# A change to a kernel

A Trainium2 kernel in raw Bass. Each change is traced through the code before it is run; then its result is given, and at the end why.

## The inputs

From the reference program:

~~~python
D_MODEL = 1024
BATCH = 1
SEQ = 512
DEPTH = 1
BLOCK = 128
EPS = 1e-6
MLA_HEADS = 8
MLA_NOPE = 64
MLA_ROPE = 32
MLA_V = 64
MLA_KV_RANK = 256
ROPE_THETA = 10000.0
DIL_PATTERNS = ((128, 1), (512, 4), (2048, 16))
N_DIL_GROUPS = 3
DIL_HEADS = 8
DIL_HEAD_DIM = 64
N_EXPERT_GROUPS = 4
EXPERTS_PER_GROUP = 8
N_EXPERTS = N_EXPERT_GROUPS * EXPERTS_PER_GROUP
TOP_K_EXPERT = 2
D_FF_EXPERT = 256
MLA_Q_COLS = MLA_HEADS * (MLA_NOPE + MLA_ROPE)
DIL_COLS = 3 * N_DIL_GROUPS * DIL_HEADS * DIL_HEAD_DIM
GATE_COLS = 2 * D_MODEL
IN_COLS = MLA_Q_COLS + MLA_KV_RANK + MLA_ROPE + DIL_COLS + GATE_COLS
DEPTH_2 = 2
HEAD_DIM = 64
MOBA_HEADS = 8
SB_HEADS = 8
MOBA_WIDTH = MOBA_HEADS * HEAD_DIM
SB_WIDTH = SB_HEADS * HEAD_DIM
ATTN_IN = 3 * (MOBA_WIDTH + SB_WIDTH)
ATTN_OUT = MOBA_WIDTH + SB_WIDTH
MOBA_BLOCK = 256
MOBA_TOPK = 3
MOBA_Q_CHUNK = 32
SB_Q_BLOCK = 128
ROPE_THETA_2 = 500000.0
ROPE_DIMS = HEAD_DIM // 4
GDN_HEADS = 8
GDN_HEAD_DIM = 128
GDN_CONV = 4
def setup_inputs(seed=0):
    out = dict(first_inputs(seed))
    for name, value in second_inputs(seed + 1).items():
        if name != "x":
            out[name + "_2"] = value
    return out
def setup_inputs(seed=0):
    import zlib
    import numpy as np
    out = dict(_drawn_inputs(seed))
    spreads = {}
    factors = {'norm_attn': 4.388,
     'b_gate': 8.0,
     'norm_ckv': 5.895,
     'q_norm_mla': 8.0,
     'k_norm_mla': 8.0,
     'q_norm_dil': 8.0,
     'k_norm_dil': 5.146,
     'b_router_group': 59.16,
     'b_router_expert': 21.522,
     'norm_mix_g_2': 3.19,
     'norm_ffn_g_2': 13.592,
     'gdn_norm_g_2': 26.694,
     'norm_ffn': 5.57}
    for name, (base, spread) in spreads.items():
        noise = np.random.default_rng([zlib.crc32(name.encode()), seed]).standard_normal(out[name].shape)
        drawn = base * np.exp(spread * noise) if base else spread * noise
        out[name] = jnp.asarray(drawn.astype(out[name].dtype))
    for name, factor in factors.items():
        out[name] = (out[name] * factor).astype(out[name].dtype)
    return out
~~~

## The kernel

This version passes the check below. Parts that the changes do not touch are left out, as marked.

~~~python
from contextlib import ExitStack
import numpy as np
import concourse.bass as bass
from concourse import mybir
F32 = mybir.dt.float32
F32R = mybir.dt.float32r
I32 = mybir.dt.int32
U32 = mybir.dt.uint32
ALU = mybir.AluOpType
ACT = mybir.ActivationFunctionType
AX = mybir.AxisListType
P = 128
S = 512
# ... lines 14 to 24 left out
NE = N_GRP * PER_GRP
FF = 256
CAP = 64
NPAIR = NE // 2 + 8
# ... lines 29 to 32 left out
GD = 128
CONV = 4
CHUNK = 64
# ... lines 36 to 44 left out
def constants():
    r = np.arange(P)
    part, col = r[:, None], r[None, :]
# ... lines 48 to 60 left out
    half, half2 = ROPE // 2, ROPE2 // 2
    f1 = np.float32(10000.0) ** (-np.arange(half, dtype=np.float32) / np.float32(half))
    f2 = np.float32(500000.0) ** (-np.arange(half2, dtype=np.float32) * np.float32(2.0) / np.float32(ROPE2))
    parts = {
# ... lines 65 to 77 left out
        "block": np.tile(np.arange(NPAIR), (P, 1)),
# ... lines 79 to 85 left out
    at, n, out = {}, 0, []
    for name, a in parts.items():
        a = np.asarray(a, np.float32)
        at[name] = (n, a.shape[1])
# ... lines 90 to 93 left out
    out, at = {}, 0
# ... lines 95 to 103 left out
    def __init__(self, k, engine, name, staged=True):
        self.k, self.engine, self.n, self.base = k, engine, 0, 0
# ... lines 106 to 112 left out
    def at(self, i):
        return self.sem, self.base + i
# ... lines 115 to 226 left out
        self.bank = [ctx.enter_context(nc.psum_tensor(f"bank{i}", [P, 512], F32)) for i in range(8)]
# ... lines 228 to 233 left out
        self.cols = self.sb("cols", [P, sum(n for _, n in COLS.values())])
# ... lines 235 to 259 left out
        for engine in (nc.tensor, nc.scalar, nc.vector, nc.gpsimd):
# ... lines 261 to 264 left out
    def pair(self, name, n):
        return self.sb(name + "_hi", [P, n, S], F32R), self.sb(name + "_lo", [P, n, S], F32R)
# ... lines 267 to 269 left out
    def const(self, name, rows=P):
# ... lines 271 to 281 left out
    both = (k.mixed[:, row:row + 4, :].rearrange("p a t -> p (a t)"), k.arena[:, 0:4 * S])
    return [both[i // 2][:, i % 2 * H * P:(i % 2 + 1) * H * P].rearrange("p (h t) -> p h t", h=H) for i in range(NT)]
EVEN, ODD = (slice(0, HD), slice(0, H, 2)), (slice(HD, P), slice(1, H, 2))
# ... lines 285 to 327 left out
def block_lo_dve(k, b):
    dve = k.nc.vector
    dve.wait_ge(*b.hi_ready)
    dve.tensor_tensor(b.lo, b.chunk.w, b.hi.bitcast(F32), ALU.subtract).then_inc(*k.block_lo.one())
    b.ready = k.block_lo.last()
    b.chunk.freed = [b.ready]
def block_lo_pool(k, b):
    pool = k.nc.gpsimd
    pool.wait_ge(*b.hi_ready)
    pool.tensor_tensor(b.lo, b.chunk.w, b.hi.bitcast(F32), ALU.subtract).then_inc(*k.early_lo.one())
# ... lines 338 to 349 left out
        mm = block_rows_pe(k, b, kk, bank, tokens, b.k0 + kk == KD - 1)
# ... lines 351 to 381 left out
        for x, bank in ((u, banks[0]), (v, banks[1])):
# ... lines 383 to 387 left out
        for x, bank in ((u, banks[0]), (v, banks[1])):
# ... lines 389 to 403 left out
        mm = pe.matmul(bank[:], u.hi[:, kk, :], act[1][:, kk, :], start=False, stop=kk == KD - 1)
    mm.then_inc(*k.product.one())
def split_product_pe(k, u, act, bank, first=True, last=True, rows=None):
# ... lines 407 to 413 left out
        mm = pe.matmul(bank[:], u.lo[:, kk, :], act[0][:, kk, :], start=False, stop=last and kk == u.kt - 1)
# ... lines 415 to 484 left out
        mm = pe.matmul(k.bank[5][:, i:i + 1], k.scr[11 + (KD - 1) % 2][:, i * P:(i + 1) * P], k.const("ones")[:, 0:1],
                       start=False, stop=True, skip_group_check=True)
# ... lines 487 to 494 left out
        mm = pe.matmul(k.bank[7][:, i * P:(i + 1) * P], k.roots[:, i:i + 1].to_broadcast([P, P]), k.const("ident"),
                       start=True, stop=True)
# ... lines 497 to 590 left out
def lead_split_dve(k, lead, n):
    dve, u = k.nc.vector, lead.units[n]
    dve.wait_ge(*u.high)
    dve.tensor_tensor(u.lo[:], u.chunk.w, u.hi[:].bitcast(F32), ALU.subtract).then_inc(*k.lead_rest.one())
    u.low = k.lead_rest.last()
    u.chunk.freed.append(u.low)
def lead_split_pool(k, lead, n):
    pool, u = k.nc.gpsimd, lead.units[n]
    pool.wait_ge(*u.high)
    pool.tensor_tensor(u.lo[:], u.chunk.w, u.hi[:].bitcast(F32), ALU.subtract).then_inc(*k.lead_rest_pool.one())
# ... lines 601 to 613 left out
    for half, dst in ((0, out), (4, other)):
# ... lines 615 to 627 left out
    pairs = list(zip(lead.units[0:2], banks))
# ... lines 629 to 631 left out
        for x, bank in pairs:
# ... lines 633 to 637 left out
        for x, bank in pairs:
# ... lines 639 to 650 left out
        mm = pe.matmul(k.bank[5][:, 8 + n:9 + n], lead.sums[n][:, 0:P], k.const("ones")[:, 0:1], start=True, stop=True)
# ... lines 652 to 678 left out
        mm = pe.matmul(bank[:], u.hi[:, kk, :], act[1][:, kk, :], start=False, stop=kk == KD - 1)
# ... lines 680 to 696 left out
def head_square_act(k, t, src, heads, width, ready):
# ... lines 698 to 701 left out
    act.activation(heads_of(k.scr[t % 3][:, 0:heads * width], heads), src, ACT.Square).then_inc(*k.squared.one())
# ... lines 703 to 712 left out
def head_scale_dve(k, t, src, heads, width, out, factor=None):
# ... lines 714 to 723 left out
    dve.tensor_tensor(out, src, ss.unsqueeze(2).to_broadcast([P, heads, width]), ALU.mult).then_inc(*k.normed.one())
# ... lines 725 to 790 left out
    at = slice(i * P, (i + 1) * P)
    k.nc.scalar.copy(pair[0][:, 0:4, at], k.mixed[:, 0:4, at]).then_inc(*k.shifted.one())
def split_tile_dve(k, pair, i):
    at = slice(i * P, (i + 1) * P)
    k.nc.vector.tensor_tensor(pair[1][:, 0:4, at], k.mixed[:, 0:4, at], pair[0][:, 0:4, at].bitcast(F32), ALU.subtract
                              ).then_inc(*k.scaled.one())
def heads_attention_act(k, jobs, pair=None):
# ... lines 798 to 824 left out
def heads_attention_dve(k, jobs, out, pair=None):
# ... lines 826 to 936 left out
        self.layer, self.c, self.acc, self.half = layer, c, acc, None
# ... lines 938 to 954 left out
        rows = KD // 2 if p.half else KD
# ... lines 956 to 987 left out
    p.half = k.mod_half.last()
# ... lines 989 to 997 left out
        done = k.dve_step if kk < KD - 1 else k.mod_summed
# ... lines 999 to 1010 left out
        mm = pe.matmul(k.bank[7][:, p.c * n + j:p.c * n + j + 1], acc[:, j * P:(j + 1) * P],
                       k.const("ones")[:, 0:1], start=True, stop=True)
# ... lines 1013 to 1018 left out
def modulation_end_dve(k, layer, done=None):
# ... lines 1020 to 1039 left out
def setup_pool(k):
    pool, io = k.nc.gpsimd, k.io
    pool.dma_start(k.cols[:], io["cols"]).then_inc(k.parameters_in, 16)
# ... lines 1043 to 1066 left out
    k.rows = k.sb("rows", [P, sum(n for _, n in ROWS.values())])
# ... lines 1068 to 1107 left out
        for f, (turn, add) in enumerate(((0.0, 0.0), (0.25, two_pi / 4))):
# ... lines 1109 to 1154 left out
def dilated_project_act(k, g, blocks, queries, kt, v):
    act = k.nc.scalar
    for t in range(48 + 1):
# ... lines 1158 to 1169 left out
        if n is not None and n < 8:
# ... lines 1171 to 1173 left out
            if part == 0:
                rows, heads = EVEN
                act.activation(queries[i][rows, heads, :], src[rows, :, :], ACT.Identity, scale=gain[rows, :])
                rows, heads = ODD
# ... lines 1178 to 1265 left out
        mm = pe.transpose(k.bank[3][0:DIL_H, i * P:(i + 1) * P], coef[:, i * DIL_H:(i + 1) * DIL_H], k.const("ident"))
# ... lines 1267 to 1269 left out
        at = (2 * NT + i) * DIL_H
        mm = pe.matmul(k.bank[2][:, at:at + DIL_H], t8[:, 2, i * P:(i + 1) * P], eye, start=True, stop=True)
# ... lines 1272 to 1281 left out
        bank = k.bank[(0, 1, 3, 4)[i]]
# ... lines 1283 to 1300 left out
def combine_dve(k, outs, t8, e, coef):
    dve = k.nc.vector
    n = NT * DIL_H
    low, part = k.scr[11][:, 0:n], k.scr[12][:, 0:GROUPS * n]
# ... lines 1305 to 1314 left out
    dve.tensor_tensor(e3[:, 0, :], low, m0, ALU.subtract).then_inc(*k.reduced.one())
# ... lines 1316 to 1378 left out
    half = ROPE // 2
# ... lines 1380 to 1504 left out
def mla_keys_pool(k, krope):
    pool = k.nc.gpsimd
    half = ROPE // 2
# ... lines 1508 to 1518 left out
    pool.tensor_tensor(t1, view(0), view(1), ALU.subtract).then_inc(*k.pool_step.one())
# ... lines 1520 to 1584 left out
def add_residual_dve(k, bank, j, gate, halved=None):
# ... lines 1586 to 1605 left out
def branch_lo_dve(k, branch, n):
    dve = k.nc.vector
    for r in range(BRANCH):
        dve.wait_ge(*k.shifted.at(BRANCH * n + r + 1))
        dve.tensor_tensor(branch[1][:, r, :], k.mixed[:, BRANCH * n + r, :], branch[0][:, r, :].bitcast(F32),
                          ALU.subtract).then_inc(*k.scaled.one())
# ... lines 1612 to 1685 left out
def merge(k, back):
# ... lines 1687 to 1689 left out
    chunks = []
# ... lines 1691 to 1704 left out
        self.pair, self.j, self.slot, self.units, self.wait_out = pair, j, slot, units, wait_out
def swiglu_pe(k, steps, h, hid, mod, lead, following):
    pe = k.nc.tensor
    pairs = outs = 0
    for s, st in enumerate(steps):
        if st.pair:
# ... lines 1711 to 1714 left out
            elif pairs == (1 if lead else 0):
# ... lines 1716 to 1720 left out
        else:
# ... lines 1722 to 1728 left out
            for n, u in enumerate(st.units):
# ... lines 1730 to 1738 left out
def swiglu_act(k, steps, hid, lead, following):
    act = k.nc.scalar
    pairs = 0
    for s in range(len(steps)):
# ... lines 1743 to 1746 left out
        elif following and s + 2 == len(steps):
# ... lines 1748 to 1768 left out
def swiglu_dve(k, steps, hid, gate, mod, lead, following, modulated):
    dve = k.nc.vector
    pairs = outs = 0
    for s in range(len(steps)):
# ... lines 1773 to 1776 left out
        st = steps[s]
        if st.pair:
# ... lines 1779 to 1795 left out
            dve.tensor_tensor(hid[1][:, st.slot, :], g[:], hid[0][:, st.slot, :].bitcast(F32), ALU.subtract
# ... lines 1797 to 1841 left out
def swiglu(k, plan, gain, shift, lead=None, following=None):
# ... lines 1843 to 1855 left out
    swiglu_pe(k, steps, h, hid, {s + 2: p for s, p in enumerate(pieces)}, lead, following)
# ... lines 1857 to 1859 left out
    swiglu_dve(k, steps, hid, lambda j: k.mod[:, layer, 5, j:j + 1], dict(enumerate(pieces)), lead, following,
# ... lines 1861 to 1875 left out
        i, half = n // 2, n % 2
# ... lines 1877 to 1885 left out
        i, half = n // 2, n % 2
# ... lines 1887 to 1889 left out
def router_pe(k, r):
# ... lines 1891 to 1895 left out
        mm = pe.matmul(k.bank[3][0:nl, :], k.router[:, kk, :], k.hT[:, kk, :], start=kk == 0, stop=kk == KD - 1)
# ... lines 1897 to 1900 left out
        mm = pe.transpose(k.bank[4][:, i * nl:(i + 1) * nl], k.scr[8][0:nl, i * P:(i + 1) * P],
                          k.const("ident", nl)[:, 0:nl])
# ... lines 1903 to 1908 left out
        mm = pe.matmul(tally[0:NE, 0:1], r.both[:, i, :], k.const("ones")[:, 0:1], start=i == 0, stop=i == NT - 1)
    mm.then_inc(*k.scored.one())
    mm = pe.matmul(rank[:, 0:NT * NE], k.const("before"), r.both.rearrange("p t e -> p (t e)"), start=True, stop=False,
                   skip_group_check=True)
    for j in range(NT - 1):
        later = rank[:, (j + 1) * NE:NT * NE].rearrange("p (t e) -> p t e", e=NE)
        mm = pe.matmul(later, k.const("ones"), r.both[:, j:j + 1, :].to_broadcast([P, NT - 1 - j, NE]), start=False,
                       stop=j == NT - 2, skip_group_check=True)
    mm.then_inc(*k.finished.one())
    pe.wait_ge(*k.reduced.at(1))
    before = k.const("before", NE)[:, 0:NE]
    nblk = r.blocks[0:NE, 1:2]
    pe.matmul(tally[0:NE, 1:2], before, nblk, start=True, stop=False)
    pe.matmul(tally[0:NE, 1:2], k.const("ident", NE)[:, 0:NE], nblk, start=False, stop=True)
    pe.matmul(tally[:, 2:2 + NE], nblk.to_broadcast([NE, P]), before, start=True, stop=True
# ... lines 1924 to 1929 left out
        mm = pe.matmul(k.bank[7][:, 0:NPAIR], r.in_slot[:, n, :], r.in_tile[:, n, :], start=n == 0, stop=n == 2 * NT - 1)
# ... lines 1931 to 1941 left out
def router_dve(k, r):
# ... lines 1943 to 1963 left out
    dve.tensor_tensor(g8[:, :, 0:N_GRP], g8[:, :, 0:N_GRP], top[:, :, 0:1].to_broadcast([P, NT, N_GRP]), ALU.subtract
# ... lines 1965 to 1986 left out
    dve.tensor_tensor(stat[:, 2, :], top[:, :, 1], top[:, :, 0], ALU.subtract).then_inc(*k.inverted.one())
# ... lines 1988 to 2005 left out
    cnt, nblk, end, per = r.blocks[0:NE, 0:1], r.blocks[0:NE, 1:2], r.blocks[0:NE, 2:3], r.blocks[0:NE, 4:11]
# ... lines 2007 to 2019 left out
    dve.tensor_copy(end, tally[0:NE, 1:2]).then_inc(*step.one())
    dve.wait_ge(*step.last())
    dve.tensor_scalar(r.blocks[0:NE, 11:11 + NOVER], k.const("block", NE)[:, 0:NOVER], end, None, ALU.is_ge
# ... lines 2023 to 2050 left out
    for n in range(2 * NT):
        dve.tensor_scalar(r.in_slot[:, n, :], r.slot_row, r.withinf[:, n:n + 1], None, ALU.is_equal)
        dve.tensor_scalar(r.in_tile[:, n, :], k.const("block"), r.tilef[:, n:n + 1],
# ... lines 2054 to 2056 left out
class Routes:
# ... lines 2058 to 2066 left out
        self.both = self.take(NT * NE).rearrange("p (t e) -> p t e", t=NT)
# ... lines 2068 to 2081 left out
    def take(self, n, dt=None):
        a = self.L[:, self.used:self.used + n]
        self.used += n
        return a if dt is None else a.bitcast(dt)
class Load:
    def __init__(self, slot, w, kt, block):
# ... lines 2088 to 2090 left out
        self.over = block - NE
        self.src = (w[block].rearrange("(p k) n -> p (k n)", k=kt) if block < NE else
# ... lines 2093 to 2111 left out
def plan_load(k, slots, name, kt, block):
    slot = slots.pop(0)
    slots.append(slot)
    return Load(slot, k.io[name], kt, block)
# ... lines 2116 to 2294 left out
def collect_sums_pe(k, i):
    pe = k.nc.tensor
    for half in range(2):
        n = 2 * i + half
        pe.wait_ge(*k.squared.at(n + 1))
        for a in range(4):
            mm = pe.matmul(k.bank[3][:, i:i + 1], k.scr[11 + n % 2][:, a * P:(a + 1) * P], k.const("ones")[:, 0:1],
                           start=n == 0 and a == 0, stop=half == 1 and a == 3, skip_group_check=True)
# ... lines 2303 to 2307 left out
        for half in range(2):
# ... lines 2309 to 2317 left out
def open_moe(k):
# ... lines 2319 to 2323 left out
    for i, slot in enumerate(k.expert_slots):
# ... lines 2325 to 2346 left out
    pairs = [Pair(p) for p in order]
# ... lines 2348 to 2363 left out
    pairs = [(r.xb[0], r.xb[1]), (r.xb[2], r.yb[0]), (r.yb[1], r.yb[2]), (last[:, 0:D], last[:, D:2 * D])]
# ... lines 2365 to 2370 left out
def groups_project_pe(k, blocks, wide):
    pe = k.nc.tensor
    tokens = lambda i: slice(i * P, (i + 1) * P)
    first_blocks_pe(k, blocks[:4], k.bank[0:4], tokens)
    for t in range(16, 64):
# ... lines 2376 to 2380 left out
        if n is not None and n < 8:
# ... lines 2382 to 2385 left out
    for m, b in enumerate(wide):
# ... lines 2387 to 2395 left out
def groups_project_act(k, blocks, va, qb, kb, vb):
    act = k.nc.scalar
    for t in range(64 + 32 + 1):
# ... lines 2399 to 2401 left out
        if n is not None:
# ... lines 2403 to 2415 left out
    half = ROPE2 // 2
# ... lines 2417 to 2420 left out
def groups_project_dve(k, blocks, queries, ka):
    dve = k.nc.vector
    for t in range(88):
# ... lines 2424 to 2426 left out
        if n is not None and n < 8:
            dve.wait_ge(*k.turned.at(n + 1))
            src = k.bank[n][:].rearrange("p (a t) -> p a t", a=4)
            if n < 4:
                rows, heads = EVEN
                dve.wait_ge(*k.padded_pool.last())
                dve.tensor_copy(queries[n][rows, heads, :], src[rows, :, :])
                rows, heads = ODD
                dve.tensor_copy(queries[n][rows, heads, :], src[rows, :, :]).then_inc(*k.dve_copied.one())
            else:
                dve.tensor_copy(ka[:, :, n % 4 * P:(n % 4 + 1) * P], src).then_inc(*k.dve_copied.one())
def plan_groups(k):
    w_in = k.io["attn_w_in_2"]
    blocks = [b for n, part in enumerate(TOKEN_PARTS) for b in plan_blocks(k, w_in, part * 512, 512, first=4 * n)]
    wide = [Block(k, 16 + 4 * n + m, k.weights.plan(w_in, part * 512 + m * P, P), 0, P)
            for n, part in enumerate((3, 4)) for m in range(4)]
# ... lines 2443 to 2474 left out
        self.both = k.arena[:, 0:2 * S].rearrange("p (a n) -> p a n", a=2)
        self.w = [k.scr[1 + b] for b in range(5)]
        self.bank = [k.bank[b] for b in STICK_BANK]
# ... lines 2478 to 2490 left out
def stick_scores_pe(k, st, p, b):
# ... lines 2492 to 2495 left out
    bank = st.bank[b]
    if b == 2:
        mm = pe.matmul(bank[:].rearrange("p (a n) -> p a n", a=2), keys(2), st.padded[:, 2 * p:2 * p + 2, 2 * P:S],
                       start=True, stop=True)
    elif b > 2:
        mm = pe.matmul(bank[:], keys(0), st.padded[:, 2 * p + b - 3, :], start=True, stop=True)
    else:
        pe.matmul(bank[:, 3 * P:S], keys(3), st.padded[:, 2 * p + b, 3 * P:S], start=True, stop=True)
        mm = pe.matmul(bank[:, 0:3 * P], keys(1), st.padded[:, 2 * p + b, P:S], start=False, stop=True,
                       skip_group_check=True)
    mm.then_inc(*k.scored.one())
def stick_sums_pe(k, st, p, b):
    pe = k.nc.tensor
    bank = st.bank[b]
    ready = {2: "later2", 0: "later1", 1: "later1", 3: "mask3", 4: "mask4"}[b]
    pe.wait_ge(*k.reduced.at(7 * p + SUMS[ready]))
    pe.matmul(bank[:], k.const("neg_from"), st.u[b], start=False, stop=False, skip_group_check=True)
    if b == 2:
        mm = pe.matmul(bank[:].rearrange("p (a n) -> p a n", a=2)[:, :, P:2 * P], k.const("neg_before"),
                       st.both[:, :, 3 * P:S], start=False, stop=True, skip_group_check=True)
    elif b > 2:
        mm = pe.matmul(bank[:, P:S], k.const("neg_ones"), st.both[:, b - 3, 0:3 * P], start=False, stop=True,
                       skip_group_check=True)
    else:
        mm = pe.matmul(bank[:, P:3 * P], k.const("neg_before"), st.u[2][:, b * 2 * P:(b + 1) * 2 * P], start=False,
                       stop=True, skip_group_check=True)
    mm.then_inc(*k.turned.one())
def stick_weigh_pe(k, st, p):
# ... lines 2524 to 2528 left out
    for i in range(NT):
        for a in range(2):
            h = 2 * p + a
            mm = pe.matmul(out[a * HD:(a + 1) * HD, i * P:S], st.vb[:, i, h * HD:(h + 1) * HD], st.weights(a, i),
                           start=i == 0, stop=i == NT - 1, skip_group_check=True)
# ... lines 2534 to 2542 left out
        mm = pe.matmul(bank[:], u.lo[:, kk, :], act[0][:, first + kk, :], start=False, stop=kk == 3)
# ... lines 2544 to 2558 left out
    for part in ((0, 1, 2), (3,)):
# ... lines 2560 to 2575 left out
def stick_pe(k, st, units, pair):
# ... lines 2577 to 2582 left out
    for p in range(H // 2):
        following = list(STICK) if p + 1 < H // 2 else []
        early_rows_pe(k, units, pair, p)
        for n, b in enumerate(STICK):
# ... lines 2587 to 2631 left out
def stick_dve(k, st, units, pair, gate):
# ... lines 2633 to 2635 left out
    for p in range(H // 2):
# ... lines 2637 to 2642 left out
        for b in STICK:
# ... lines 2644 to 2648 left out
            dve.tensor_tensor(diagonal(b, u), diagonal(b, u), over_blocks(b, k.const("before")), ALU.mult
# ... lines 2650 to 2671 left out
def stick_out_dve(k, pair, p):
    dve = k.nc.vector
    dve.wait_ge(*k.shifted.at(p + 2))
    dve.tensor_tensor(pair[1][:, 4 + p, :], k.bank[5 + p % 2][:], pair[0][:, 4 + p, :].bitcast(F32), ALU.subtract
# ... lines 2676 to 2687 left out
def head_groups(k, blocks, wide, w_out, gate):
    chunks = [k.weights.plan(w_out, j * P, P, kt=4, k0=k0) for k0 in (0, 4) for j in range(KD)]
# ... lines 2690 to 2705 left out
    units = [Unit(k, n, ch) for n, ch in enumerate(chunks)]
    padded = k.arena[:, 4 * S:12 * S].rearrange("p (h t) -> p h t", h=H)
    pad_queries(k, qb, padded, units)
    st = Stick(k, padded, kb, vb)
# ... lines 2710 to 2714 left out
    load_weights_sp(k, chunks)
HG = 4
def grouped(a):
    return a.rearrange("p (h t) -> p h t", h=HG)
def block(s, hh):
    return s[:, hh * P:(hh + 1) * P]
# ... lines 2721 to 2723 left out
        both = k.sb("gate_pairs", [P, 2, NT, 2 * H])
# ... lines 2725 to 2731 left out
def gates_pe(k, gt, h):
    pe = k.nc.tensor
    bank = k.bank[6]
    pe.wait_ge(*k.scaled.at(1))
    for kk in range(KD):
        for term, (a, b) in enumerate(((0, 0), (0, 1), (1, 0))):
# ... lines 2738 to 2743 left out
        mm = pe.transpose(bank[:, i * 2 * H:(i + 1) * 2 * H], k.scr[9][0:2 * H, i * P:(i + 1) * P],
                          k.const("ident", 2 * H)[:, 0:2 * H])
# ... lines 2746 to 2752 left out
def gates_act(k, gt, ch, before):
    act = k.nc.scalar
    step = k.act_step
    act.wait_ge(*before)
# ... lines 2757 to 2775 left out
def gates_dve(k, gt, ch):
# ... lines 2777 to 2779 left out
    dve.tensor_tensor(gt.ab[1][:], ch.w, gt.ab[0][:].bitcast(F32), ALU.subtract).then_inc(*k.scaled.one())
# ... lines 2781 to 2799 left out
    dve.tensor_tensor(flat(gt.kdec), k.bank[6][:, 64 + NT * H:64 + 2 * NT * H], flat(gt.gcum), ALU.subtract
                      ).then_inc(*k.normed.one())
    yield
NCH = 3 * HG
def channels_pe(k, units, h, hg, other, tiles):
    pe = k.nc.tensor
# ... lines 2806 to 2812 stand in the diff
            if s == 2 and hg == 0:
                split_rows_pe(k, units[2], h, k.bank[2])
            elif s > 1 or hg > 0:
                split_product_pe(k, units[s], h, k.bank[s % 4])
# ... lines 2817 to 2819 left out
        if 0 <= n < NCH:
# ... lines 2821 to 2829 left out
            elif n < 2 * HG:
                if n == HG:
                    pe.wait_ge(*k.reduced.at(1))
                for i in range(NT):
                    at = i * HG + n - HG
                    mm = pe.matmul(k.bank[7][:, at:at + 1], block(acc, i), k.const("ones")[:, 0:1], start=True,
                                   stop=True)
                mm.then_inc(*k.summed.one())
            if n >= HG:
                src = k.heads[1][:, n - HG, :] if n < 2 * HG else acc
                if n >= HG + 2:
                    pe.wait_ge(*k.act_copied.at(n - HG - 1))
                for i in range(NT):
                    mm = pe.transpose(k.bank[4 + n % 2][:, i * P:(i + 1) * P], block(src, i), k.const("ident"))
# ... lines 2844 to 2853 left out
def channels_act(k, units, gt, tok, hg, other):
    act = k.nc.scalar
    for s in range(NCH + 4):
# ... lines 2857 to 2863 left out
        if n < NCH:
# ... lines 2865 to 2869 left out
            else:
                act.activation(k.heads[part][:, hh, :], acc[:], ACT.Silu).then_inc(*k.rooted.one())
                act.wait_ge(*k.rooted.at(n + 1))
                act.activation(acc[:], k.heads[part][:, hh, :], ACT.Square).then_inc(*k.squared.one())
# ... lines 2874 to 2889 left out
        dve.wait_ge(*k.lead_scaled.at(n + 1))
        dve.tensor_scalar(k.scr[5 + n][:], k.scr[5 + n][:], k.lead_bias[:, n:n + 1], None, ALU.add
                          ).then_inc(*k.dve_step.one())
    dve.wait_ge(*k.dve_step.last())
# ... lines 2894 to 2900 stand in the diff
        ct = n // HG * H + hg * HG + n % HG
        tap = lambda d: k.conv_w[:, CONV - 1 - d, ct:ct + 1]
        if n == 0 and hg == 0:
            first_channels_dve(k)
# ... lines 2905 to 2927 left out
    sums, rows = k.bank[7][0:8, :], k.scr[11][0:8, :]
# ... lines 2929 to 2940 left out
def lengths_dve(k, gt, hg):
    dve = k.nc.vector
    hs = slice(hg * HG, (hg + 1) * HG)
# ... lines 2944 to 2947 left out
        dve.wait_ge(*k.exped.at(2))
    for out, col in ((gt.bk, gt.beta), (gt.bek, gt.bexp), (gt.kd, gt.kdec)):
        last = dve.tensor_tensor(out, col[:, :, hs], gt.rk, ALU.mult)
    last.then_inc(*k.dve_copied.one())
# ... lines 2952 to 2957 stand in the diff
    "level": {"PE": ["turn"] + [f"{e}{l}" for l in X_LEVELS for e in ("am", "xn", "xt") if l < LEVELS - 1 or e != "xn"],
              "ACT": ["xn"] + [f"am{l}" for l in X_LEVELS],
# ... lines 2960 to 2967 stand in the diff
        self.c, self.events = Count(k, engine, name, staged=False), events
    def done(self, i, event):
        assert self.c.n - self.c.base == i // 2 * len(self.events) + self.events.index(event), event
        return self.c.one()
    def at(self, i, event):
        return self.c.at(i // 2 * len(self.events) + self.events.index(event) + 1)
class Part:
    def __init__(self, k, part, n):
        self.pe, self.act, self.dve, self.pool = (
            Lane(k, engine, f"{engine}_{part}{n}".lower(), EVENTS[part][engine]) if engine in EVENTS[part] else None
            for engine in ("PE", "ACT", "DVE", "POOL"))
OWN = HG * CHUNK
# ... lines 2980 to 2983 left out
def half(c):
    return slice(c * CHUNK, (c + 1) * CHUNK)
def own_block(a, c, hh):
    return a[half(c), hh * CHUNK:(hh + 1) * CHUNK]
class Tile:
    def __init__(self, k, i, hg):
        self.i, self.hg, n = i, hg, i % 2
        self.tok = slice(i * P, (i + 1) * P)
        self.chunks = [slice(i * P + c * CHUNK, i * P + (c + 1) * CHUNK) for c in range(2)]
        self.hs = slice(hg * HG, (hg + 1) * HG)
        part = slice(n * OWN, (n + 1) * OWN)
# ... lines 2995 to 2998 left out
            self.dec, self.at = (k.own[i][:, 1 + j, :] for j in range(2))
        else:
            self.dec, self.at = (k.scr[4 + n][:, j * OWN:(j + 1) * OWN] for j in range(2))
        self.ends = k.ends[i]
        self.freed = {}
        self.a, self.b, self.c, self.d = k.bank[4 * n:4 * n + 4]
        self.begin, self.level, self.end = k.lanes[n]
def over_heads(a):
    return a.unsqueeze(1).to_broadcast([P, HG, CHUNK])
def per_head(a):
    return a.unsqueeze(2).to_broadcast([P, HG, P])
def eight(pe, bank, left, right):
    for hh in range(HG):
        for c in range(2):
# ... lines 3013 to 3016 left out
def begin_pe(k, t, gt):
    pe = k.nc.tensor
    i, first, (qT, kT) = t.i, t.hg * HG, k.heads
# ... lines 3020 to 3023 left out
    for hh in range(HG):
        for c in range(2):
            mm = pe.matmul(t.a[half(c), hh * P:(hh + 1) * P],
                           gt.g[:, i, first + hh:first + hh + 1].to_broadcast([P, CHUNK]), k.const("chunk_upto"),
# ... lines 3028 to 3032 left out
    eight(pe, t.c, lambda c, hh: kT[:, hh, t.chunks[c]], lambda c, hh: kT[:, hh, t.chunks[c]]
# ... lines 3034 to 3038 left out
    eight(pe, t.a, lambda c, hh: gt.bk[:, i, hh:hh + 1].to_broadcast([P, CHUNK]),
# ... lines 3040 to 3042 left out
    eight(pe, t.c, lambda c, hh: kT[:, hh, t.chunks[c]], lambda c, hh: qT[:, hh, t.chunks[c]]
# ... lines 3044 to 3068 left out
def end_pe(k, t, following, before, ktok, vtok, state):
    pe = k.nc.tensor
    i, qT = t.i, k.heads[0]
    pe.wait_ge(*t.level.dve.at(i, f"xt{LEVELS - 1}"))
    pe.wait_ge(*t.level.pool.at(i, "vb"))
    if following:
# ... lines 3075 to 3081 stand in the diff
                mm = pe.matmul(t.c[half(part), hh * P + c * CHUNK:hh * P + (c + 1) * CHUNK],
                               t.kb[half(c), hh * P + part * CHUNK:hh * P + (part + 1) * CHUNK],
                               own_block(t.xt, c, hh), start=True, stop=True)
        return mm
    keys_by(0).then_inc(*t.end.pe.done(i, "w0"))
    for hh in range(HG):
# ... lines 3088 to 3090 left out
    mm.then_inc(*t.end.pe.done(i, "u"))
    pe.wait_ge(*t.end.pe.at(i, "w0"))
    keys_by(1).then_inc(*t.end.pe.done(i, "w"))
    yield
# ... lines 3095 to 3126 stand in the diff
            for part in range(2):
                mm = pe.matmul(t.a[half(part), at:at + CHUNK], t.u[rows, hh * P + part * CHUNK:hh * P + (part + 1) * CHUNK],
                               own_block(t.dec, cc, hh), start=False, stop=True, skip_group_check=True)
        if cc == 0:
            yield
    mm.then_inc(*t.end.pe.done(i, "o"))
def begin_act(k, t, gt):
# ... lines 3134 to 3136 left out
    for hh in range(HG):
        dec = t.dec[:, hh * CHUNK:(hh + 1) * CHUNK]
# ... lines 3139 to 3145 left out
    act.copy(t.ends[:].rearrange("p (h n) -> p h n", n=2), grouped(t.erow[:])[:, :, CHUNK - 1:P:CHUNK]
             ).then_inc(*t.begin.act.done(i, "ends"))
# ... lines 3148 to 3158 left out
def end_act(k, t):
    act = k.nc.scalar
    i = t.i
    act.wait_ge(*t.end.pe.at(i, "u"))
    if i >= 2:
        act.wait_ge(*t.end.pe.at(i - 2, "o"))
    act.copy(t.u[:], t.a[:]).then_inc(*t.end.act.done(i, "u"))
    act.wait_ge(*t.end.pe.at(i, "w"))
    act.copy(t.w[:], t.c[:]).then_inc(*t.end.act.done(i, "w"))
# ... lines 3168 to 3171 left out
    act.wait_ge(*t.end.pe.at(i, "o"))
    act.copy(k.mixed[:, t.hs, t.tok], grouped(t.a[:])).then_inc(*t.end.act.done(i, "o"))
def begin_dve(k, t, gt):
    dve = k.nc.vector
    i = t.i
    logs = gt.gcum[:, i, t.hs].unsqueeze(2).to_broadcast([P, HG, CHUNK])
# ... lines 3178 to 3182 left out
    dve.tensor_tensor(own3(t.dec), own3(t.dec), logs, ALU.subtract).then_inc(*t.begin.dve.done(i, "dec"))
# ... lines 3184 to 3190 left out
    dve.tensor_tensor(own(t.at), own(t.at), own(t.a), ALU.mult).then_inc(*t.begin.dve.done(i, "at"))
    dve.wait_ge(*t.begin.dve.at(i, "at"))
    dve.tensor_tensor(own3(t.xt), own3(t.at), over_heads(k.const("levels")[:, 0:CHUNK]), ALU.mult
                      ).then_inc(*t.begin.dve.done(i, "am0"))
    dve.wait_ge(*t.begin.dve.at(i, "am0"))
    dve.tensor_tensor(own3(t.xt), over_heads(k.const("own_ident")), own3(t.xt), ALU.subtract
# ... lines 3197 to 3200 left out
def low_dve(k, t, l):
    k.nc.vector.tensor_tensor(own3(t.low), own3(t.at), over_heads(k.const("levels")[:, l * CHUNK:(l + 1) * CHUNK]),
                              ALU.mult).then_inc(*t.level.dve.done(t.i, f"low{l}"))
def level_dve(k, t):
# ... lines 3205 to 3211 left out
    for l in X_LEVELS:
# ... lines 3213 to 3216 left out
        if l < LEVELS - 1:
            dve.wait_ge(*t.level.pe.at(i, f"xn{l}"))
            dve.tensor_tensor(own(t.xn), own(t.xn), own(t.b), ALU.subtract).then_inc(*t.level.dve.done(i, f"xn{l}"))
        dve.wait_ge(*t.level.pe.at(i, f"xt{l}"))
        dve.tensor_tensor(own(t.xt), own(t.xt), own(t.d), ALU.subtract).then_inc(*t.level.dve.done(i, f"xt{l}"))
        yield
def end_dve(k, t, state):
    dve = k.nc.vector
    i = t.i
# ... lines 3226 to 3242 stand in the diff
    pool = k.nc.gpsimd
    i, qT = t.i, k.heads[0]
    yield
    yield
    yield
    pool.wait_ge(*t.begin.act.at(i, "ends"))
    pool.wait_ge(*t.begin.pe.at(i, "qb"))
    pool.tensor_tensor(qT[:, :, t.tok], qT[:, :, t.tok], grouped(t.erow[:]), ALU.mult).then_inc(*t.begin.pool.done(i, "q"))
# ... lines 3251 to 3253 left out
def level_pool(k, t, gt, ktok, vtok):
# ... lines 3255 to 3258 left out
    if i >= 2:
        pool.wait_ge(*t.end.pe.at(i - 2, "w"))
    pool.tensor_tensor(grouped(t.kb[:]), grouped(ktok[:, i, :]), per_head(gt.bek[:, i, :]), ALU.mult
# ... lines 3262 to 3265 left out
    pool.tensor_tensor(grouped(ktok[:, i, :]), grouped(ktok[:, i, :]), per_head(gt.kd[:, i, :]), ALU.mult
                       ).then_inc(*t.level.pool.done(i, "kd"))
BEGIN_ROUNDS = {"PE": ((0, 1, 2, 3), (3, 3, 4, 5), (6, 8, 10, 12), (7, 9, 11, 13)),
                "DVE": ((0, 1, 2, 3), (3, 4, 4, 5), (6, 8, 10, 12), (7, 9, 11, 13))}
TAIL_ROUNDS = {"PE": (0, 1, 1, 2), "ACT": (0, 1, 1, 2, 2), "DVE": (0,)}
HALVES_ROUNDS = {"ACT": (20, 22, 24, 26), "DVE": (22, 24, 26, 28)}
LEVEL_ROUNDS = (range(4, 16), range(5, 17), range(15, 27), range(16, 28))
END_ROUNDS = ((16, 17, 18, 19, 20), (17, 21, 22, 23, 24), (26, 27, 28, 29, 30), (27, 31, 32, 33, 34))
def in_turn(begins, levels, ends, engine="DVE"):
    plan = [(levels[0], LEVEL_ROUNDS[0]), (levels[2], LEVEL_ROUNDS[2]), (ends[0], END_ROUNDS[0]),
            (ends[1], END_ROUNDS[1]), (levels[1], LEVEL_ROUNDS[1]), (levels[3], LEVEL_ROUNDS[3])]
    plan += list(zip(begins, BEGIN_ROUNDS[engine])) + [(ends[2], END_ROUNDS[2]), (ends[3], END_ROUNDS[3])]
# ... lines 3278 to 3291 left out
        for part in lane:
# ... lines 3293 to 3303 left out
def delta_heads(k, hg, gt, h, tok, state, units, gates, before, following):
    ktok, vtok = tok
    on_pe, on_act, on_dve = gates
    ch_pe = channels_pe(k, units, h, hg, on_pe, before)
    ch_act = channels_act(k, units, gt, tok, hg, on_act)
    ch_dve = channels_dve(k, units, gt, hg, on_dve, state, before)
# ... lines 3310 to 3314 left out
    pe = in_turn([begin_pe(k, t, gt) for t in tiles], [level_pe(k, t) for t in tiles],
                 [end_pe(k, t, tiles[t.i + 2] if t.i < 2 else None, tiles[t.i - 1] if t.i else None, ktok, vtok, state)
                  for t in tiles], "PE")
    act = in_turn([begin_act(k, t, gt) for t in tiles], [level_act(k, t) for t in tiles], [end_act(k, t) for t in tiles])
    dve = in_turn([begin_dve(k, t, gt) for t in tiles], [level_dve(k, t) for t in tiles],
                  [end_dve(k, t, state) for t in tiles])
    pool = in_turn([begin_pool(k, t) for t in tiles], [level_pool(k, t, gt, ktok, vtok) for t in tiles], none)
    pe.append((ch_pe, TAIL_ROUNDS["PE"]))
    act.append((ch_act, TAIL_ROUNDS["ACT"]))
    dve.append((ch_dve, TAIL_ROUNDS["DVE"]))
# ... lines 3325 to 3328 left out
    dve.append((halves_dve(k, following), HALVES_ROUNDS["DVE"]))
# ... lines 3330 to 3332 left out
    return tiles[2:]
def gated_bank(k, n):
    return k.bank[(0, 1, 2, 6)[n % 4]]
def gated_pe(k, units, h, rows, tiles, pair, following):
    pe = k.nc.tensor
# ... lines 3338 to 3344 stand in the diff
            split_product_pe(k, units[n], h, gated_bank(k, n))
        for m in range(4 * n, 4 * n + 4) if n < 2 else ():
            pe.wait_ge(*k.exped.at(m + 1))
            pe.matmul(k.bank[7][0:8, :], k.const("strip")[:, 15 - m:23 - m], k.scr[m % 4][:], start=m == 0,
                      stop=m == H - 1).then_inc(*k.summed.one())
        m = n - 2
        if m >= 0:
            if m == 0:
                pe.wait_ge(*k.inverted.at(1))
            if m == 1:
                for t in tiles[1:]:
                    pe.wait_ge(*t.end.act.at(t.i, "o"))
# ... lines 3357 to 3361 left out
    for part in (range(KD - 2), range(KD - 2, KD)):
# ... lines 3363 to 3409 left out
def gated_dve(k, units, rows, pair, gate, following):
# ... lines 3411 to 3419 left out
    def row(n):
        dve.wait_ge(*k.shifted.at(n + 1))
        dve.tensor_tensor(pair[1][:, n, :], k.mixed[:, n, :], pair[0][:, n, :].bitcast(F32), ALU.subtract
# ... lines 3423 to 3448 left out
class Delta:
    def __init__(self, k):
# ... lines 3451 to 3456 left out
        self.last = [Unit(k, n, ch) for n, ch in enumerate(last)]
def delta_net(k, plan, gate, lead, following):
# ... lines 3459 to 3463 left out
    state = k.sb("state", [P, HG, GD])
    k.cleared = Count(k, "DVE", "cleared", staged=False)
    k.ends = [k.sb(f"ends{i}", [P, 2 * HG]) for i in range(NT)]
# ... lines 3467 to 3469 left out
    rows = k.scr[12]
    k.push_area()
    qT, kT, ktok, vtok = (k.sb(name, [P, HG, S]) for name in ("qT", "kT", "ktok", "vtok"))
    k.heads = (qT, kT)
    on_act, on_dve = gates_act(k, gt, ab, lead.ended), gates_dve(k, gt, ab)
    lead_norm(k, lead, k.bank[0:2], (on_act, on_dve))
    tiles = delta_heads(k, 0, gt, h, (ktok, vtok), state, channels[0], (gates_pe(k, gt, h), on_act, on_dve), (),
                        channels[1][:3])
    tiles = delta_heads(k, 1, gt, h, (ktok, vtok), state, channels[1], (iter(()),) * 3, tiles, last[:3])
    k.pop_area()
    pair = k.pair("mixed", KD)
# ... lines 3481 to 3490 left out
    done = k.semaphore("out_done")
# ... lines 3492 to 3495 left out
def build(nc, io, at, out):
    with ExitStack() as ctx:
# ... lines 3498 to 3500 left out
        mod = lambda layer, part: (lambda kk: k.mod[:, layer, part, kk if isinstance(kk, slice) else slice(kk, kk + 1)])
# ... lines 3502 to 3550 left out
def kernel(**inputs):
# ... lines 3552 to 3555 left out
    cols = lambda v: np.ascontiguousarray(v.reshape(-1, P).T)
    twice = lambda v: np.ascontiguousarray(np.concatenate([v, v], -1).T)
    column = {
        "norm_attn": cols(a["norm_attn"]), "norm_ffn": cols(a["norm_ffn"]), "b_gate": cols(a["b_gate"]),
        "norm_ckv": cols(a["norm_ckv"]), "norm_mix": cols(a["norm_mix_g_2"]), "norm_ffn2": cols(a["norm_ffn_g_2"]),
        "final": cols(a["final_norm_g_2"]), "c": cols(a["c_2"]), "gdn_norm": cols(a["gdn_norm_g_2"]),
        "qdil": twice(a["q_norm_dil"][0]), "kdil": twice(a["k_norm_dil"][0]),
        "ada_b": cols(a["ada_b_2"]), "conv": cols(a["gdn_conv_w_2"]),
# ... lines 3564 to 3566 left out
    arrays = {
        "consts": table,
        "xT": np.ascontiguousarray(a["x"][0].T),
        "cols": np.ascontiguousarray(np.concatenate([column[name] for name in COLS], 1)),
# ... lines 3571 to 3586 left out
~~~

## The check

Each version is built for the chip and then run in the instruction-level simulator with its race detector on. The run must end, and the outputs must be finite and agree with the reference within bounds. A version can fail by a data race, a semaphore race, a deadlock, NaN or inf, wrong values, a read of memory that it has not written, or a refusal by the build. The simulator fills memory that was never written with NaN and refuses most reads of bytes that still belong to an earlier tile.

## Change 1, to the kernel above

~~~diff
--- before.py
+++ after.py
@@ -2806,7 +2806,7 @@
     for s in range(NCH + 3):
         for t in {0: tiles[:1], 3: tiles[1:]}.get(s, ()):
             pe.wait_ge(*t.end.act.at(t.i, "o"))
-            pe.wait_ge(*t.end.dve.at(t.i, "s1"))
+            pe.wait_ge(*t.end.dve.at(t.i, f"s1{len(HEAD_PAIRS) - 1}"))
         if s < NCH:
             if s >= 4:
                 pe.wait_ge(*k.evacuated.at(s - 3))
@@ -2894,7 +2894,7 @@
 def channels_dve(k, units, gt, hg, other, state, tiles):
     dve = k.nc.vector
     for t in tiles[1:]:
-        dve.wait_ge(*t.end.dve.at(t.i, "s1"))
+        dve.wait_ge(*t.end.dve.at(t.i, f"s1{len(HEAD_PAIRS) - 1}"))
     dve.memset(state[:], 0.0).then_inc(*k.cleared.one())
     for n in range(NCH):
         acc, bank = k.scr[n % 6], k.bank[n % 4]
@@ -2952,6 +2952,8 @@
 def rows_memset_dve(k, rows):
     k.nc.vector.memset(rows[:], 0.0).then_inc(*k.dve_copied.one())
 X_LEVELS = range(1, LEVELS)
+HEAD_PAIRS = [range(2 * n, 2 * n + 2) for n in range(HG // 2)]
+PAIR_STEPS = [(e, n) for e in "vs" for n in range(len(HEAD_PAIRS))]
 EVENTS = {
     "begin": {"PE": ["rb", "gb", "bb", "qb"], "ACT": ["dec", "erow", "ends"],
               "DVE": ["min", "dec", "at0", "at", "am0", "xt0", "attn"], "POOL": ["q", "mask"]},
@@ -2960,8 +2962,9 @@
               "DVE": ["low1"] + [e for l in X_LEVELS for e in
                                  ([f"low{l + 1}", f"xn{l}", f"xt{l}"] if l < LEVELS - 1 else [f"xt{l}"])],
               "POOL": ["kb", "vb", "kd"]},
-    "end": {"PE": ["w0", "u", "w", "v0", "o0", "s0", "v1", "o1", "s1", "o"], "ACT": ["u", "w", "o"],
-            "DVE": ["v0", "s0", "v1", "s1"]},
+    "end": {"PE": ["w0", "u", "w"] + [f"{e}{c}{n}" for c in range(2) for e, n in PAIR_STEPS] + ["o"],
+            "ACT": ["u", "w", "o"],
+            "DVE": [f"{e}{c}{n}" for c in range(2) for e, n in PAIR_STEPS]},
 }
 class Lane:
     def __init__(self, k, engine, name, events):
@@ -3075,7 +3078,7 @@
         pe.wait_ge(*following.begin.dve.at(i + 2, "attn"))
     else:
         pe.wait_ge(*t.end.act.at(i - 2, "o"))
-        pe.wait_ge(*t.end.dve.at(i - 2, "s1"))
+        pe.wait_ge(*t.end.dve.at(i - 2, f"s1{len(HEAD_PAIRS) - 1}"))
     def keys_by(c):
         for hh in range(HG):
             for part in range(2):
@@ -3095,32 +3098,33 @@
     for cc in range(2):
         rows = half(cc)
         pe.wait_ge(*t.end.act.at(i, "w"))
-        if cc == 1:
-            pe.wait_ge(*t.end.dve.at(i, "s0"))
-        elif before:
-            pe.wait_ge(*before.end.dve.at(i - 1, "s1"))
-        else:
+        if cc == 0 and not before:
             pe.wait_ge(*k.cleared.at(t.hg + 1))
-        for hh in range(HG):
-            mm = pe.matmul(t.c[rows, hh * P:(hh + 1) * P], t.w[:, hh * P + cc * CHUNK:hh * P + (cc + 1) * CHUNK],
-                           state[:, hh, :], start=True, stop=True)
-        mm.then_inc(*t.end.pe.done(i, f"v{cc}"))
+        for n, heads in enumerate(HEAD_PAIRS):
+            if cc == 1:
+                pe.wait_ge(*t.end.dve.at(i, f"s0{n}"))
+            elif before:
+                pe.wait_ge(*before.end.dve.at(i - 1, f"s1{n}"))
+            for hh in heads:
+                mm = pe.matmul(t.c[rows, hh * P:(hh + 1) * P], t.w[:, hh * P + cc * CHUNK:hh * P + (cc + 1) * CHUNK],
+                               state[:, hh, :], start=True, stop=True)
+            mm.then_inc(*t.end.pe.done(i, f"v{cc}{n}"))
         pe.wait_ge(*t.begin.pool.at(i, "q"))
         for hh in range(HG):
             at = hh * P + cc * CHUNK
             for part in range(2):
-                mm = pe.matmul(t.a[half(part), at:at + CHUNK], state[:, hh, half(part)], qT[:, hh, t.chunks[cc]],
-                               start=cc == 0 and hh == 0, stop=False, skip_group_check=True)
-        mm.then_inc(*t.end.pe.done(i, f"o{cc}"))
+                pe.matmul(t.a[half(part), at:at + CHUNK], state[:, hh, half(part)], qT[:, hh, t.chunks[cc]],
+                          start=cc == 0 and hh == 0, stop=False, skip_group_check=True)
         yield
-        pe.wait_ge(*t.end.dve.at(i, f"v{cc}"))
         pe.wait_ge(*t.level.pool.at(i, "kd"))
-        for hh in range(HG):
-            for part in range(2):
-                at = hh * P + part * CHUNK
-                mm = pe.matmul(t.c[half(part), hh * P:(hh + 1) * P], ktok[rows, i, at:at + CHUNK],
-                               block(t.u, hh)[rows, :], start=True, stop=True)
-        mm.then_inc(*t.end.pe.done(i, f"s{cc}"))
+        for n, heads in enumerate(HEAD_PAIRS):
+            pe.wait_ge(*t.end.dve.at(i, f"v{cc}{n}"))
+            for hh in heads:
+                for part in range(2):
+                    at = hh * P + part * CHUNK
+                    mm = pe.matmul(t.c[half(part), hh * P:(hh + 1) * P], ktok[rows, i, at:at + CHUNK],
+                                   block(t.u, hh)[rows, :], start=True, stop=True)
+            mm.then_inc(*t.end.pe.done(i, f"s{cc}{n}"))
         pe.wait_ge(*t.begin.pool.at(i, "mask"))
         for hh in range(HG):
             at = hh * P + cc * CHUNK
@@ -3226,17 +3230,21 @@
     yield
     for cc in range(2):
         rows = half(cc)
-        dve.wait_ge(*t.end.pe.at(i, f"v{cc}"))
         dve.wait_ge(*t.end.act.at(i, "u"))
-        dve.tensor_tensor(t.u[rows, :], t.u[rows, :], t.c[rows, :], ALU.subtract).then_inc(*t.end.dve.done(i, f"v{cc}"))
+        for n, heads in enumerate(HEAD_PAIRS):
+            cols = slice(heads[0] * P, (heads[-1] + 1) * P)
+            dve.wait_ge(*t.end.pe.at(i, f"v{cc}{n}"))
+            dve.tensor_tensor(t.u[rows, cols], t.u[rows, cols], t.c[rows, cols], ALU.subtract
+                              ).then_inc(*t.end.dve.done(i, f"v{cc}{n}"))
         yield
-        dve.wait_ge(*t.end.pe.at(i, f"s{cc}"))
         dve.wait_ge(*t.begin.act.at(i, "ends"))
-        for hh in range(HG):
-            st = dve.scalar_tensor_tensor(out=state[:, hh, :], in0=state[:, hh, :],
-                                          scalar=t.ends[:, 2 * hh + cc:2 * hh + cc + 1],
-                                          in1=t.c[:, hh * P:(hh + 1) * P], op0=ALU.mult, op1=ALU.add)
-        st.then_inc(*t.end.dve.done(i, f"s{cc}"))
+        for n, heads in enumerate(HEAD_PAIRS):
+            dve.wait_ge(*t.end.pe.at(i, f"s{cc}{n}"))
+            for hh in heads:
+                st = dve.scalar_tensor_tensor(out=state[:, hh, :], in0=state[:, hh, :],
+                                              scalar=t.ends[:, 2 * hh + cc:2 * hh + cc + 1],
+                                              in1=t.c[:, hh * P:(hh + 1) * P], op0=ALU.mult, op1=ALU.add)
+            st.then_inc(*t.end.dve.done(i, f"s{cc}{n}"))
         if cc == 0:
             yield
 def begin_pool(k, t):
@@ -3338,7 +3346,7 @@
     for n in range(H + 2):
         for t in {0: tiles[:1], 3: tiles[1:]}.get(n, ()):
             pe.wait_ge(*t.end.act.at(t.i, "o"))
-            pe.wait_ge(*t.end.dve.at(t.i, "s1"))
+            pe.wait_ge(*t.end.dve.at(t.i, f"s1{len(HEAD_PAIRS) - 1}"))
         if n < H:
             if n >= 4:
                 pe.wait_ge(*k.rooted.at(n - 3))
~~~

### Trace

**1. Hunks in order.**
- `channels_pe`, `channels_dve`, `gated_pe`: the wait name `"s1"` becomes `f"s1{len(HEAD_PAIRS) - 1}"`, that is `"s11"`.
- New names `HEAD_PAIRS` and `PAIR_STEPS`. With `HG = 4` they are `[range(0,2), range(2,4)]` and `[(v,0),(v,1),(s,0),(s,1)]`.
- `EVENTS["end"]`: PE gets 12 events (`w0,u,w,v00,v01,s00,s01,v10,v11,s10,s11,o`) instead of 10, and DVE gets 8 instead of 4. Events `o0` and `o1` are gone.
- `end_pe`: the state products into `t.c` and the update products into `t.c` are issued per head pair, with a wait and an increment per pair. The wait on tile `i-2` is renamed.
- `end_dve`: the subtract of `t.c` from `t.u` and the state update are done per pair.

**2. Do the lane counts match the order of increments?** `done` asserts that `self.c.n - self.c.base == i // 2 * len(self.events) + self.events.index(event)`. For tile 0 on DVE the order is v00, v01, then s00, s01, then v10, v11, s10, s11, giving indices 0 to 7. Tile 2, on the same lane, starts at 8. On PE, `keys_by(0)` is 0, `u` 1, `keys_by(1)` 2, then v00=3, v01=4, s00=5, s01=6, v10=7, v11=8, s10=9, s11=10, o=11. Both orders equal the lists, so the assertion holds at every call printed. A left-out user of `"o0"` cannot be excluded from here; none is printed.

**3. Are the tail waits equally strong?** `t.end.dve.at(3, "s11")` is 1·8+7+1 = 16, the last DVE increment for tile 3. It follows the last `scalar_tensor_tensor` of heads 2 and 3, and VectorE is strict FIFO. The memset of `state` and the reuse of `t.c` therefore keep their old order.

**4. Is `state` read before it is written, or overwritten while read?** For tile 0, cc=0, the wait is `k.cleared.at(t.hg + 1)`, placed before the pair loop. For later tiles pair 0 waits for `s10` of the previous tile and pair 1 for `s11`. For cc=1 the waits are `s00`, then `s01`. Heads 0,1 are written by the `st` before `s{c}0`, heads 2,3 by the `st` before `s{c}1`, so each pair reads its own finished heads. The output product reads all four heads after both waits. DVE overwrites heads 0,1 only after PE's `s{cc}0`, which comes behind the output matmuls in program order; the Trainium skill's TensorE page states that matmuls start and complete in program order. Dropping `o0` and `o1` therefore removes no needed order.

**5. Are `t.u` addresses safe?** DVE subtracts columns 0..255 and 256..511 separately, each after `t.end.act.at(i, "u")`. The update product for pair 0 reads `block(t.u, 0)` and `block(t.u, 1)` after DVE `v{cc}0`; the final decay product reads all columns after both pair waits have passed. Every byte read has been finished.

**6. Is there a cycle?** Tile 0, cc=0: PE issues v00 and v01 without waiting for DVE; DVE does v00, v01; PE does s00, s01; DVE does s00, s01; PE does v10 after s00, v11 after s01. Each wait is for something earlier in the chain, and the yields stay where they were. The round counts per generator do not change.

**7. What about the PSUM bank of `t.c`?** `t.a, t.b, t.c, t.d = k.bank[4*n:4*n+4]`; each bank is `[P, 512]` fp32, 2 KiB per partition, so `t.c` for tile 0 is `k.bank[2]`, exactly one bank. The pairs occupy columns 0..255 and 256..511 of that same bank. In the removed code PE finished all four heads, incremented `v{cc}` once, and only then did DVE read `t.c[rows, :]`; PE's next work, the output products, went to `t.a`, another bank.

Now, tile 0, cc=0: PE writes `t.c[0:64, 0:256]` and increments v00 (value 4). It goes straight on to `t.c[0:64, 256:512]`: the added `if cc == 1` and `elif before` are both false for tile 0, so there is no wait between the pairs. DVE is released by value 4 and runs `dve.tensor_tensor(t.u[rows, cols], t.u[rows, cols], t.c[rows, cols], ALU.subtract)` with cols 0..255 on rows 0..63. TensorE writes and VectorE reads bank 2, quadrants 0 and 1, and nothing orders one against the other.

**8. Do disjoint columns close that?** They close it for bytes. They do not for the bank: the Trainium skill's PSUM page says that accesses by two engines to one bank and 32-partition quadrant collide even on disjoint columns, that hardware does not arbitrate, and that a semaphore must guard by bank and quadrant. Here the rows are the same, so the quadrants are too.

**9. Does it recur?** After DVE's v00, PE may write the s00 products into columns 0..255 over all 128 partitions, while DVE's v01 subtract still reads columns 256..511 of rows 0..63. Later PE writes s01 while DVE reads columns 0..255 for the s00 state update. For cc=1, PE's v10 needs only s00, so it writes bank 2 rows 64..127 while DVE reads columns 256..511 of all rows for s01. The same four overlaps occur for each of the four tiles in both head groups, on banks 2 and 6.

**10. Operands.** The DVE subtract has one PSUM input and one SBUF input and writes SBUF; `scalar_tensor_tensor` has its old operands. Matmul outputs stay in one bank, each with `start=True, stop=True`, and nothing accumulates over another group in `t.c`. These are legal.

**11. Weighing.** Data dependences, event counts and progress hold. What remains is the unordered TensorE write and VectorE read of one bank and quadrant, first in tile 0 between v00 and the v01 products. It is present by construction, not by chance of schedule. The forecast is a data race reported as a PSUM bank conflict; the doubt is whether the race detector judges by bank or by bytes alone, since by bytes the accesses are disjoint.

Verdict before the run: it fails with a data race (chance of passing: 30 in 100).

### Result

The version failed with a data race.

~~~text
PsumBankConflict: PSUM bank conflict (core 0): DVE READ(bank2) and the earlier PE WRITE(bank2) both use PSUM bank 2, partitions 0-31, and nothing orders them: the earlier instruction is PE instruction #7781 and engine DVE is only synchronized with PE instructions through #7779.
Prior Instruction I-17604 :  PE Matmult out=[dt.float32@bank2_set+384:[[512, 64], [1, 128]]] in=[dt.float32@sb_state_9_set+384:[[512, 128], [1, 128]], dt.float32@sb_scratch1_set+384:[[512, 128], [1, 64]]] start_tensor_calc=True stop_tensor_calc=True tile_size=(128, 64) tile_position=(0, 0)  update:S[pe_end0]++1
Current Instruction I-17976 : DVE TensorTensor wait:S[pe_end0]>=4 out=[dt.float32@sb_scratch0_set:[[512, 64], [1, 256]]] in=[dt.float32@sb_scratch0_set:[[512, 64], [1, 256]], dt.float32@bank2_set:[[512, 64], [1, 256]]] op=AluOpType.subtract  update:S[dve_end0]++1
~~~

## Why change 1 failed

Another version passed the same check. Against the failing version:

~~~diff
--- before.py
+++ after.py
@@ -3006,6 +3006,9 @@
         self.freed = {}
         self.a, self.b, self.c, self.d = k.bank[4 * n:4 * n + 4]
         self.begin, self.level, self.end = k.lanes[n]
+        self.pairs = (self.c, self.b if i >= 2 else self.c)
+    def pair(self, n):
+        return n if self.pairs[0] is not self.pairs[1] else len(HEAD_PAIRS) - 1
 def over_heads(a):
     return a.unsqueeze(1).to_broadcast([P, HG, CHUNK])
 def per_head(a):
@@ -3102,11 +3105,11 @@
             pe.wait_ge(*k.cleared.at(t.hg + 1))
         for n, heads in enumerate(HEAD_PAIRS):
             if cc == 1:
-                pe.wait_ge(*t.end.dve.at(i, f"s0{n}"))
+                pe.wait_ge(*t.end.dve.at(i, f"s0{t.pair(n)}"))
             elif before:
                 pe.wait_ge(*before.end.dve.at(i - 1, f"s1{n}"))
             for hh in heads:
-                mm = pe.matmul(t.c[rows, hh * P:(hh + 1) * P], t.w[:, hh * P + cc * CHUNK:hh * P + (cc + 1) * CHUNK],
+                mm = pe.matmul(t.pairs[n][rows, hh * P:(hh + 1) * P], t.w[:, hh * P + cc * CHUNK:hh * P + (cc + 1) * CHUNK],
                                state[:, hh, :], start=True, stop=True)
             mm.then_inc(*t.end.pe.done(i, f"v{cc}{n}"))
         pe.wait_ge(*t.begin.pool.at(i, "q"))
@@ -3118,11 +3121,11 @@
         yield
         pe.wait_ge(*t.level.pool.at(i, "kd"))
         for n, heads in enumerate(HEAD_PAIRS):
-            pe.wait_ge(*t.end.dve.at(i, f"v{cc}{n}"))
+            pe.wait_ge(*t.end.dve.at(i, f"v{cc}{t.pair(n)}"))
             for hh in heads:
                 for part in range(2):
                     at = hh * P + part * CHUNK
-                    mm = pe.matmul(t.c[half(part), hh * P:(hh + 1) * P], ktok[rows, i, at:at + CHUNK],
+                    mm = pe.matmul(t.pairs[n][half(part), hh * P:(hh + 1) * P], ktok[rows, i, at:at + CHUNK],
                                    block(t.u, hh)[rows, :], start=True, stop=True)
             mm.then_inc(*t.end.pe.done(i, f"s{cc}{n}"))
         pe.wait_ge(*t.begin.pool.at(i, "mask"))
@@ -3233,17 +3236,17 @@
         dve.wait_ge(*t.end.act.at(i, "u"))
         for n, heads in enumerate(HEAD_PAIRS):
             cols = slice(heads[0] * P, (heads[-1] + 1) * P)
-            dve.wait_ge(*t.end.pe.at(i, f"v{cc}{n}"))
-            dve.tensor_tensor(t.u[rows, cols], t.u[rows, cols], t.c[rows, cols], ALU.subtract
+            dve.wait_ge(*t.end.pe.at(i, f"v{cc}{t.pair(n)}"))
+            dve.tensor_tensor(t.u[rows, cols], t.u[rows, cols], t.pairs[n][rows, cols], ALU.subtract
                               ).then_inc(*t.end.dve.done(i, f"v{cc}{n}"))
         yield
         dve.wait_ge(*t.begin.act.at(i, "ends"))
         for n, heads in enumerate(HEAD_PAIRS):
-            dve.wait_ge(*t.end.pe.at(i, f"s{cc}{n}"))
+            dve.wait_ge(*t.end.pe.at(i, f"s{cc}{t.pair(n)}"))
             for hh in heads:
                 st = dve.scalar_tensor_tensor(out=state[:, hh, :], in0=state[:, hh, :],
                                               scalar=t.ends[:, 2 * hh + cc:2 * hh + cc + 1],
-                                              in1=t.c[:, hh * P:(hh + 1) * P], op0=ALU.mult, op1=ALU.add)
+                                              in1=t.pairs[n][:, hh * P:(hh + 1) * P], op0=ALU.mult, op1=ALU.add)
             st.then_inc(*t.end.dve.done(i, f"s{cc}{n}"))
         if cc == 0:
             yield
~~~

The message names tile 0, `cc=0`. PE increments `pe_end0` for `w0`, `u`, `w`, `v00`, so `v00` is value 4. It then goes on to heads 2 and 3 with no wait, because `if cc == 1` and `elif before` are both false. The prior matmul writes bank2+384 from state+384 (384 = 3·128): head 3, whose increment is `v01`. The DVE subtract waits only for `pe_end0>=4` and reads columns 0..255 of the same 64 partitions. It is therefore ordered through #7779 and not #7781. The bytes are disjoint, but bank 2 and partitions 0-31 are shared.

The rule is in the message and on the PSUM page of the Trainium skill: guard by bank and quadrant. The earlier kernel had one `v{cc}` increment after all four heads, and PE then moved to `t.a`.

The repair cures it. For `i < 2` both pairs use `t.c`, and `t.pair(n)` makes every `v` and `s` wait on the tile's own events name pair 1, which restores the all-heads order within the tile. For `i >= 2` pair 1 moves to `t.b`, another bank.

A chip is exposed too: that page reports TensorE writes against VectorE reads at disjoint columns of one bank and quadrant raising `PSUM_COLLISION`, with wrong reads. This kernel on a chip: not run.

The trace in hindsight. The forecast was right. Step 7 decided it: value 4 releases DVE while PE writes columns 256..511 of bank 2 unordered, which is the pair the message prints; step 8 supplied the rule. The result settles the doubt in step 11: the detector judges by bank and partitions, not by bytes. The further overlaps in step 9 follow from the printed waits but are not run, since the check stopped at the first. In the passing version they are gone through the full-pair waits for tiles 0 and 1 and the separate bank for tiles 2 and 3. Step 2 could not exclude unseen users of `o0`.

To carry over. When one semaphore step over a PSUM tile is split into per-column pieces, check whether the pieces share a bank and quadrant: the consumer of the first piece must not be released while TensorE still writes the next one there, even at disjoint columns.
